# A change to a kernel

A Trainium2 kernel in raw Bass. Each change is traced through the code before it is run; then its result is given, and at the end why.

## The inputs

From the reference program:

~~~python
D_MODEL = 1024
BATCH = 1
SEQ = 256
DEPTH = 4
DEC_BATCH = 1
DEC_SEQ = 1024
PAST_LEN = 512
GRID_W = 64
N_MIXERS = 3
N_A = (DEPTH + 2) // 3
N_B = (DEPTH + 1) // 3
N_C = DEPTH // 3
BRANCH = D_MODEL
HEAD_DIM = 64
N_HEADS = BRANCH // HEAD_DIM
KV_HEADS = 4
GROUPS = N_HEADS // KV_HEADS
MLA_Q_LORA = 384
MLA_KV_LORA = 256
MLA_NOPE = 64
MLA_ROPE = 32
MLA_V = HEAD_DIM
WINDOW = 128
Q_BLOCK = 128
ROPE_THETA = 10000.0
EPS = 1e-6
NEG_INF = -1e30
MLA_IN = MLA_Q_LORA + MLA_KV_LORA + MLA_ROPE + BRANCH
GQA_IN = N_HEADS * HEAD_DIM + 2 * KV_HEADS * HEAD_DIM + BRANCH
kernel_name = "hybrid_diffusion_prefix_mla_gqa_swa_step"
F32 = jnp.float32
_drawn_inputs = setup_inputs
def setup_inputs(seed: int = 0) -> dict:
    key = jax.random.key(seed)
    ks = jax.random.split(key, 26)
    nrm = jax.random.normal
    D = D_MODEL
    return {
        "x_prompt": nrm(ks[0], (BATCH, SEQ, D), F32),
        "x_sample": nrm(ks[1], (DEC_BATCH, DEC_SEQ, D), F32),
        "cache_mla_ckv": nrm(ks[2], (DEC_BATCH, N_A, PAST_LEN, MLA_KV_LORA), F32),
        "cache_mla_kpe": nrm(ks[3], (DEC_BATCH, N_A, PAST_LEN, MLA_ROPE), F32),
        "cache_gqa_k": nrm(ks[4], (DEC_BATCH, N_B, PAST_LEN, KV_HEADS, HEAD_DIM), F32),
        "cache_gqa_v": nrm(ks[5], (DEC_BATCH, N_B, PAST_LEN, KV_HEADS, HEAD_DIM), F32),
        "cache_swa_k": nrm(ks[6], (DEC_BATCH, N_C, PAST_LEN, KV_HEADS, HEAD_DIM), F32),
        "cache_swa_v": nrm(ks[7], (DEC_BATCH, N_C, PAST_LEN, KV_HEADS, HEAD_DIM), F32),
        "c": nrm(ks[8], (DEC_BATCH, D), F32),
        "c_ctx": nrm(ks[9], (D,), F32),
        "norm_g": 1.0 + 0.1 * nrm(ks[10], (DEPTH, D), F32),
        "w_ada": 0.5 * D ** -0.5 * nrm(ks[11], (DEPTH, D, 3 * D), F32),
        "b_ada": 0.01 * nrm(ks[12], (DEPTH, 3 * D), F32),
        "w_out": BRANCH ** -0.5 * nrm(ks[13], (DEPTH, BRANCH, D), F32),
        "mla_w_in": D ** -0.5 * nrm(ks[14], (N_A, D, MLA_IN), F32),
        "mla_q_norm": 1.0 + 0.1 * nrm(ks[15], (N_A, MLA_Q_LORA), F32),
        "mla_w_uq": MLA_Q_LORA ** -0.5 * nrm(ks[16], (N_A, MLA_Q_LORA, N_HEADS * (MLA_NOPE + MLA_ROPE)), F32),
        "mla_kv_norm": 1.0 + 0.1 * nrm(ks[17], (N_A, MLA_KV_LORA), F32),
        "mla_w_ukv": MLA_KV_LORA ** -0.5 * nrm(ks[18], (N_A, MLA_KV_LORA, N_HEADS * (MLA_NOPE + MLA_V)), F32),
        "gqa_w_in": D ** -0.5 * nrm(ks[19], (N_B, D, GQA_IN), F32),
        "gqa_q_norm": 1.0 + 0.1 * nrm(ks[20], (N_B, HEAD_DIM), F32),
        "gqa_k_norm": 1.0 + 0.1 * nrm(ks[21], (N_B, HEAD_DIM), F32),
        "swa_w_in": D ** -0.5 * nrm(ks[22], (N_C, D, GQA_IN), F32),
        "swa_sink": nrm(ks[23], (N_C, N_HEADS), F32),
        "final_norm_g": 1.0 + 0.1 * nrm(ks[24], (D,), F32),
    }
def setup_inputs(seed=0):
    import zlib
    import numpy as np
    out = dict(_drawn_inputs(seed))
    spreads = {}
    factors = {'cache_mla_ckv': 8.0,
     'cache_mla_kpe': 8.0,
     'cache_gqa_k': 8.0,
     'cache_gqa_v': 8.0,
     'cache_swa_k': 6.772,
     'cache_swa_v': 5.69,
     'b_ada': 4.088,
     'mla_q_norm': 8.0,
     'gqa_q_norm': 8.0,
     'swa_sink': 8.0}
    for name, (base, spread) in spreads.items():
        noise = np.random.default_rng([zlib.crc32(name.encode()), seed]).standard_normal(out[name].shape)
        drawn = base * np.exp(spread * noise) if base else spread * noise
        out[name] = __import__('jax').numpy.asarray(drawn.astype(out[name].dtype))
    for name, factor in factors.items():
        out[name] = (out[name] * factor).astype(out[name].dtype)
    return out
~~~

## The kernel

This version passes the check below. Parts that the changes do not touch are left out, as marked.

~~~python
from contextlib import ExitStack
import numpy as np
import concourse.bass as bass
from concourse import mybir
ALU = mybir.AluOpType
ACT = mybir.ActivationFunctionType
AX = mybir.AxisListType
F32 = mybir.dt.float32
F16 = mybir.dt.float16
P = 128
BANK = 512
D = 1024
KD = D // P
LAT, CTX, PAST = 1024, 256, 512
TOK = LAT + CTX
KEYS = PAST + TOK
# ... lines 17 to 20 left out
DEPTH = 4
# ... lines 22 to 50 left out
class Program:
    def __init__(self, nc, I, O):
        self.nc, self.I, self.O = nc, I, O
# ... lines 54 to 56 left out
        sb = lambda name, shape, dt: self.top.enter_context(nc.sbuf_tensor(name, shape, dt))
# ... lines 58 to 67 left out
        self.ada = sb("ada", [P, 2, 24, 2], F32)
# ... lines 69 to 88 left out
        sb = lambda name, shape, dt: stack.enter_context(self.nc.sbuf_tensor(f"{name}_{n}", shape, dt))
# ... lines 90 to 127 left out
    def start(self, nxt, CK, cache):
        nc, I, S = self.nc, self.I, self.sem
        stack, sb, bank = self.phase()
# ... lines 131 to 144 left out
        own = sb("ada_w", [P, 2, 3, KD, P], F32)
# ... lines 146 to 165 left out
        NC = len(TOK_CHUNKS)
        parts = [(c, k) for c in range(NC) for k in range(KD)]
        def place(n):
# ... lines 169 to 172 left out
        with nc.Block() as block:
# ... lines 174 to 195 left out
            def _(act):
# ... lines 197 to 231 left out
                for src, hi, lo in splits:
                    act.activation(hi, src, ACT.Copy).then_inc(s_h.h, 1)
            @block.tensor
            def _(pe):
# ... lines 236 to 242 left out
                def group(g):
# ... lines 244 to 246 left out
                    for half in range(2):
                        for strip in range(KD // 2):
                            k = half * (KD // 2) + strip
                            ins = pe.matmul(strips[g % 2][32 * strip:32 * strip + 32, 0:3 * P], sc32[:, k],
                                            aw[g % SL][:, :, k], start=(half == 0), stop=(half == 1),
                                            skip_group_check=True)
# ... lines 253 to 282 left out
            def _(dve):
# ... lines 284 to 363 left out
                for n, (src, hi, lo) in enumerate(splits):
                    dve.wait_ge(s_h.h, s_h.base + n + 1)
                    dve.tensor_tensor(lo, src, hi, ALU.subtract).then_inc(s_l.h, 1)
# ... lines 367 to 381 left out
    def out_norm(self, layer, nxt=(), kind=None, CK=None, cache=None):
        nc, I, S = self.nc, self.I, self.sem
        final = kind is None
        stack, sb, bank = self.phase()
# ... lines 386 to 405 left out
        NC = len(TOK_CHUNKS)
        done, bank_of, last_in = (0, KD), [], {}
        SHORT = (NC - 1) * KD
        ring = [2, 3, 4, 5, 0]
# ... lines 410 to 495 left out
        with nc.Block() as block:
# ... lines 497 to 526 left out
            def _(act):
                act.preload_act_table_set(ORDER_SET)
                for c in range(NC):
                    for t in range(KD):
# ... lines 531 to 539 left out
                        if c == 1 and t == 1:
                            for src, hi, lo in splits:
                                act.wait_ge(s_ld.h, s_ld.base + 16 * len(loads))
                                act.activation(hi, src, ACT.Copy).then_inc(s_h.h, 1)
# ... lines 544 to 555 left out
            def _(dve):
                dve.tensor_scalar(gts[:], gate, 1.0 / W_SCALE, None, ALU.mult).then_inc(s_gts.h, 1)
                dve.wait_ge(s_gts.h, s_gts.base + 1)
                for c, t0, n, cond in spans:
                    for t in range(KD):
# ... lines 561 to 576 left out
                        if c == 1 and t == 2:
                            for m, (src, hi, lo) in enumerate(splits):
                                dve.wait_ge(s_h.h, s_h.base + m + 1)
                                dve.tensor_tensor(lo, src, hi, ALU.subtract).then_inc(s_l.h, 1)
# ... lines 581 to 669 left out
        for landing, source, _ in nx:
# ... lines 671 to 673 left out
        for landing, _, w in nx:
# ... lines 675 to 678 left out
        for n, (landing, _, w) in enumerate(nx):
# ... lines 680 to 690 left out
    def project(self, T, KT, weights, rhs, chunks, ring_n, groups, slots, nxt, v_weights=None, begun=False):
        nc = self.nc
        N = chunks[-1][0] + chunks[-1][1]
        stack, sb, bank = self.phase()
        S = self.sem
# ... lines 696 to 745 left out
        turn = 0
        for g in groups:
            g["last"] = g["tiles"][-1]
            for t in g["tiles"]:
# ... lines 750 to 759 left out
            turn = g["s3"] = max(turn, g["s2b"] + (1 if nrm or rope else 0))
# ... lines 761 to 788 left out
            return [zs(t) for t in g["tiles"]]
# ... lines 790 to 793 left out
        with nc.Block() as block:
            @block.sync
            def _(sp):
# ... lines 797 to 806 left out
                for t in range(turns):
# ... lines 808 to 814 left out
                    for g in posts:
                        if g["s3"] == t:
                            sp.wait_ge(s_lo.h, s_lo.base + g["after"]["lo"])
                            for what, j, rows, cols, target in g["stores"]:
                                src = (zs(g["tiles"][j]) if what == "f32" else
                                       targets(g, 0 if what == "hi" else 1)[j])
# ... lines 821 to 824 left out
            def _(act):
# ... lines 826 to 832 left out
                for t in range(-1, turns):
# ... lines 834 to 854 left out
                    if t < T:
                        g = owner[t]
                        if t >= ring_n:
# ... lines 858 to 860 left out
                            else:
                                if old.get("rope"):
                                    act.wait_ge(s_st2.h, s_st2.base + old["after"]["st2"])
                                else:
                                    act.wait_ge(s_lo.h, s_lo.base + old["after"]["lo"])
# ... lines 866 to 879 left out
                            for j, tt in enumerate(g["tiles"]):
# ... lines 881 to 901 left out
            def _(dve):
# ... lines 903 to 912 left out
                for t in range(-1, turns):
# ... lines 914 to 920 left out
                    for g in posts:
                        if g["s3"] == t:
# ... lines 923 to 925 left out
                            for j, (src, h, l) in enumerate(zip(sources(g), targets(g, 0), targets(g, 1))):
                                dve.wait_ge(s_hi.h, s_hi.base + g["before"]["hi"] + j + 1)
# ... lines 928 to 930 left out
                        for j in range(1, len(g["tiles"])):
# ... lines 932 to 939 left out
                    for g in posts:
                        if g["s2"] != t or not (g.get("norm") or g.get("rope")):
                            continue
                        if above_zero(g["before"]["lo"]):
                            dve.wait_ge(s_lo.h, s_lo.base + g["before"]["lo"])
# ... lines 945 to 952 left out
                            for j, tt in enumerate(g["tiles"]):
# ... lines 954 to 962 left out
                        za, zb = zs(g["tiles"][0])[ra], zs(g["tiles"][-1])[rb]
# ... lines 964 to 1007 left out
        s_zn.done(sum(1 for g in posts if g.get("norm") and g.get("rope")))
# ... lines 1009 to 1016 left out
    def values(self, KT, W, lhs, first_kt, cache, new_v, kind, Q, K, pro=None):
        nc = self.nc
        stack, sb, bank = self.phase()
        S = self.sem
# ... lines 1021 to 1037 left out
                entries_after[min(pro["at_tile"](k), made)].append(k)
# ... lines 1039 to 1042 left out
        with nc.Block() as block:
            @block.sync
            def _(sp):
# ... lines 1046 to 1055 left out
                if new_v is not None:
                    sp.wait_ge(s_vf.h, s_vf.base + CTX // P)
# ... lines 1058 to 1064 left out
            def _(act):
# ... lines 1066 to 1072 left out
                for n in range(made):
# ... lines 1074 to 1077 left out
                    if new_v is not None and kt >= NKT - CTX // P:
                        act.activation(vf[:, kt - NKT + CTX // P], psum(n % 2), ACT.Copy, scale=1.0 / W_SCALE
                                       ).then_inc(s_vf.h, 1)
                        act.wait_ge(s_vf.h, s_vf.base + kt - NKT + CTX // P + 1)
# ... lines 1082 to 1108 left out
            def _(pool):
                self.wait_gates(pool)
                pool.memset(K[row:row + 1, :, 1, :], MAX_UNIT).then_inc(s_row.h, 1)
# ... lines 1112 to 1135 left out
    def middle(self, layer_n, CQ, CK, Q, K, pro):
        nc, I = self.nc, self.I
        stack, sb, bank = self.phase()
        S = self.sem
        ROPES, NOPES, KEYT = 4, 8, 8
        SLOTS, DEPTH_W, LANDING, BATCH = 5, 4, 4, 5
        uq, uk, uv = I["mla_uq"][layer_n], I["mla_uk"][layer_n], I["mla_uv"][layer_n]
        QK_, KK_ = QLORA // P, KVLORA // P
# ... lines 1144 to 1155 left out
        tiles = ([("rope", r) for r in range(ROPES)] + [("nope", j) for j in range(NOPES)] + [("key", 0)]
# ... lines 1157 to 1160 left out
        units = [(t, kind, j, c0, n) for t, (kind, j) in enumerate(tiles) for c0, n in columns_of[kind]]
# ... lines 1162 to 1173 left out
        for w, t in enumerate(weighted):
            kind, j = tiles[t]
            src = {"rope": uq[j % 12], "nope": uq[(4 + j) % 12], "key": uk[j]}[kind]
            nk = KK_ if kind == "key" else QK_
            after = done_with[weighted[w - DEPTH_W]] if w >= DEPTH_W else 0
            turn = weighted[w - DEPTH_W] + 1 if w >= DEPTH_W else -1
# ... lines 1180 to 1248 left out
        with nc.Block() as block:
            @block.sync
            def _(sp):
                def load(n):
                    if above_zero(n - LANDING + 1):
                        sp.wait_ge(s_wlo.h, s_wlo.base + n - LANDING + 1)
                    _, _, src, _, nk, _, _ = pieces[n]
                    sp.dma_start(wf[:, n % LANDING, 0:nk], src).then_inc(s_wld[n % LANDING].h, 16)
# ... lines 1257 to 1261 left out
                for t in range(NT):
# ... lines 1263 to 1277 left out
                    if tiles[t][0] == "value":
                        batch = batches[batch_of(tiles[t][1])]
                        if tiles[t][1] == batch.stop - 1:
                            sp.wait_ge(s_lo.h, s_lo.base + lows_of[t])
                            for s in range(2):
                                src = staged[batch_of(tiles[t][1]) % 2][:, :, s, 0:batch.stop - batch.start]
                                sp.dma_start(self.VS[0:HEADS, :, s, batch, :].rearrange("h p t c -> p h (t c)"),
                                             src.rearrange("p h t c -> p h (t c)")
                                             ).then_inc(s_vs[batch_of(tiles[t][1]) % 2].h, 16)
# ... lines 1287 to 1292 left out
            def _(act):
                pro["act_first"](act)
                def split_hi(n):
                    _, _, _, dst, nk, after, _ = pieces[n]
# ... lines 1297 to 1300 left out
                    act.activation(dst[:, 0], wf[:, b, 0:nk], ACT.Copy, scale=W_SCALE).then_inc(s_whi.h, 1)
# ... lines 1302 to 1341 left out
            def _(dve):
                pro["dve_first"](dve)
                def split_lo(n):
                    _, _, _, dst, nk, after, _ = pieces[n]
# ... lines 1346 to 1400 left out
            def _(pool):
                self.wait_gates(pool)
                pool.memset(K[MLA_QK:MLA_QK + 1, :, 1, :], MAX_UNIT).then_inc(s_row.h, 1)
# ... lines 1404 to 1451 left out
    def load_qk(self, sp, Q, K, h, b, rope_keys=False):
# ... lines 1453 to 1455 left out
        moves = [(Q[0:MLA_QK, b, 0], q[0:MLA_QK]), (Q[0:MLA_QK, b, 1], q[MLA_QK:2 * MLA_QK]),
                 (K[0:HD, b, 0], k[0:HD]), (K[0:HD, b, 1], k[HD:2 * HD])]
        if rope_keys:
            moves += [(K[HD:MLA_QK, b, 0], self.KP_m[0:ROPE]), (K[HD:MLA_QK, b, 1], self.KP_m[ROPE:2 * ROPE])]
        for dst, src in moves:
            sp.dma_start(dst, src).then_inc(s_ld.h, 16)
    def load_q(self, sp, Q, h):
        s_lq = self.sem(f"q_landed{h % 3}")
        q = self.QS_g[h].rearrange("f r n -> (f r) n")
        for dst, src in ((Q[:, h % 3, 0], q), (Q[0:HD, h % 3, 1], q[0:HD])):
            sp.dma_start(dst, src).then_inc(s_lq.h, 16)
    def load_k(self, sp, K, kv):
        s_lk = self.sem(f"k_landed{kv % 2}")
        k = self.KS_g[kv].rearrange("f r n -> (f r) n")
        for dst, src in ((K[0:HD, kv % 2, 0], k[0:HD]), (K[HD:P, kv % 2, 0], k[0:HD]), (K[0:HD, kv % 2, 1], k[HD:P])):
            sp.dma_start(dst, src).then_inc(s_lk.h, 16)
    def attention(self, kind, Q, K, ada_layer, nxt, make_values, v_home=None, o_home=None):
        nc = self.nc
        S = self.sem
        stack, sb, bank = self.phase()
        mla, swa = kind == 0, kind == 2
        scale = (MLA_QK if mla else HD) ** -0.5
        mrow = MLA_QK if mla else HD
        wide = 3 * P + KD * 32
        VC = 2 * HD + 1
        if v_home is None:
# ... lines 1482 to 1488 stand in the diff
            rows = self.cos[:, 0:3 * P]
            sc32 = self.cos[:, 3 * P:3 * P + KD * 32].rearrange("p (k m) -> p k m", k=KD)
            A = self.ada[:, ada_layer % 2]
            ada_bias = self.par[:, self.off_b + 24 * ada_layer:self.off_b + 24 * (ada_layer + 1)]
        if swa:
            sink = self.par[:, self.par.shape[1] - 16:]
# ... lines 1495 to 1503 stand in the diff
            q0 = units[u][0]
            if not swa:
                for j in range(6):
                    steps.append((u, [(2 * j, q0, 512, 0, []), (2 * j + 1, q0, 512, 512, [])], 1024))
            else:
                for j in range(2):
                    steps.append((u, [(2 * j, q0, 512, 0, []), (2 * j + 1, q0, 512, 512, [])], 1024))
                a = q0 // P
                def local(kt, off):
                    lo, hi = max(kt - 1, a), min(kt + 1, a + 3)
                    masks = []
                    if lo == kt - 1:
                        masks.append((off, 1))
                    if hi == kt + 1:
                        masks.append((off + (hi - lo) * P, 0))
                    return (4 + kt, lo * P, (hi - lo + 1) * P, off, masks)
                full = [kt for kt in range(a, a + 4) if kt > a and kt < a + 3]
                edge = a + 4 if u == 0 else a - 1
                steps.append((u, [local(full[0], 0), local(edge, 384), local(full[1], 512)], 896))
                steps.append((u, [local(a, 0), local(a + 3, 256)], 512))
        steps.append((2, [(12, LAT, CTX, 0, []), (13, LAT, CTX, CTX, [])], 512))
        NS = len(steps)
# ... lines 1526 to 1556 stand in the diff
        stream, at_step = [[], []], [[], []]
        for b in range(2):
            for j in range(NS):
                made = [(0, e) for e in own[j]] + [(1, e) for e in ahead[j]]
                if j in out_step[b]:
                    made.append((0, ("out", out_step[b][j])))
                at_step[b].append(list(range(len(stream[b]), len(stream[b]) + len(made))))
                stream[b] += made
        count = lambda k, which: sum(e[0] in which for e in order[:k])
        last_max = [e for u in range(3) for e in maxima_of(u)[-1:]]
        nmax = [sum(e[0] == "max" and e not in last_max for e in order[:k]) for k in range(NE + 1)]
        nturn = [count(k, ("turn",)) for k in range(NE + 1)]
# ... lines 1569 to 1576 stand in the diff
            return i + b // 2, b % 2
        def items(b, j, last):
            if last and b == 1:
# ... lines 1580 to 1588 stand in the diff
        def slot(i, p):
            return (i * P2 + p) % 4
        def wait_lo(eng, i, p):
            eng.wait_ge(s_pl.h, s_pl.base + i * P2 + p + 1)
# ... lines 1593 to 1598 left out
        s_me, s_red, s_m4, s_neg, s_mr = S("max_entry"), S("max_part"), S("max_row"), S("neg_max"), S("m_in_q")
# ... lines 1600 to 1607 left out
        def q_slot(h, b):
            return b if mla else h % 3
        def k_slot(h, b):
            return b if mla else h // 4 % 2
# ... lines 1612 to 1625 left out
        def load_ada(sp, group, b):
            if ada:
# ... lines 1628 to 1631 left out
        def pairs(h, b, kt_cols, q_cols):
            if mla:
                return [(K[0:MLA_QK, b, 0, kt_cols], Q[0:MLA_QK, b, 0, q_cols]),
                        (K[0:MLA_QK, b, 0, kt_cols], Q[0:MLA_QK, b, 1, q_cols]),
                        (K[0:MLA_QK + 1, b, 1, kt_cols], Q[0:MLA_QK + 1, b, 0, q_cols])]
            ks, qs = k_slot(h, b), q_slot(h, b)
            return [(K[:, ks, 0, kt_cols], Q[:, qs, 0, q_cols]),
                    (K[0:HD + 1, ks, 1, kt_cols], Q[0:HD + 1, qs, 1, q_cols])]
        def ada_turn(pe, mb, groups):
            pe.wait_ge(s_ar.h, s_ar.base + groups)
            for r in range(3):
                ins = pe.matmul(mb[:, 2 * r:2 * r + 2], rows[:, r * P:(r + 1) * P], self.fold[:], start=True, stop=True)
            ins.then_inc(s_me.h, 1)
        def take_ada(dve, mb, group):
            out = A[:, at(group * 3, 3), :]
            dve.tensor_tensor(out, mb[:, 0:6].rearrange("p (r c) -> p r c", r=3),
                              ada_bias[:, at(group * 3, 3)].unsqueeze(2).to_broadcast([P, 3, 2]), ALU.add
                              ).then_inc(s_at.h, 1)
# ... lines 1650 to 1662 stand in the diff
                    pe.wait_ge(s_red.h, s_red.base + nmax[len(before_all)])
# ... lines 1664 to 1670 stand in the diff
            if e[0] == "out":
                u = e[1]
                pair = i if u == 0 else i - 1
                if not above_zero(pair + 1):
                    return False
                pe.wait_ge(s_og.h, s_og.base + pair * 3 + u + 1)
                return True
            pair, hb = head_of(i, b, n)
            hd, k = pair * 2 + hb, order.index(e)
            if e in last_max:
                pe.wait_ge(s_neg.h, s_neg.base + hd * 3 + turn_order[e[1]] + 1)
            elif e[0] == "max":
                pe.wait_ge(s_red.h, s_red.base + hd * NM + nmax[k + 1])
            elif e[0] == "turn":
                pe.wait_ge(s_mr.h, s_mr.base + hd * 3 + nturn[k + 1])
            elif hb == 1:
                pe.wait_ge(s_ar.h, s_ar.base + pair + 1)
            elif above_zero(pair):
                pe.wait_ge(s_at.h, s_at.base + pair)
            else:
                return False
            return True
        def turn_out(pe, mb, pair, u):
            q0, nq = units[u]
            pe.wait_ge(s_on.h, s_on.base + pair * 6 + u + 4)
            for t in range(nq // P):
                ins = pe.transpose(mb[:, t * P:(t + 1) * P], o_n[:, q0 // P + t], self.eye[:])
            ins.then_inc(s_tr.h, 1)
        def gate_out(dve, mb, pair, u):
            q0, nq = units[u]
# ... lines 1701 to 1704 left out
            dve.tensor_tensor(og[:, q0:q0 + nq], mb[:, 0:nq], G[:, q0:q0 + nq], ALU.mult).then_inc(s_og.h, 1)
        def split_out(pool, pair, u):
            q0, nq = units[u]
            n = pair * 3 + u + 1
            H = lambda c: self.H[:, c, at(pair), q0:q0 + nq].rearrange("p a n -> p (a n)")
            pool.wait_ge(s_og.h, s_og.base + n)
            pool.tensor_copy(H(0), og[:, q0:q0 + nq]).then_inc(s_oh.h, 1)
            pool.wait_ge(s_oh.h, s_oh.base + n)
            pool.tensor_tensor(H(1), og[:, q0:q0 + nq], H(0), ALU.subtract).then_inc(s_ol.h, 1)
        def emit_entry(pe, i, b, n):
            mb = entry_bank(i, b, n)
            e = stream[b][n][1]
            if e[0] == "out":
                pair = i if e[1] == 0 else i - 1
                if above_zero(pair + 1):
                    wait_bank(pe, i, b, n)
                    turn_out(pe, mb, pair, e[1])
                return
            pair, hb = head_of(i, b, n)
            hd, k = pair * 2 + hb, order.index(e)
            if k == 0:
# ... lines 1726 to 1739 stand in the diff
                    if not above_zero(pair):
                        return
                    ada_turn(pe, mb, pair)
                    return
                pe.wait_ge(s_cw.h, s_cw.base + 2)
                for half in range(2):
                    pe.wait_ge(s_la[half].h, s_la[half].base + pair * 16 + 16)
                    for strip in range(KD // 2):
                        ins = pe.matmul(mb[32 * strip:32 * strip + 32, 0:3 * P], sc32[:, half * (KD // 2) + strip, :],
                                        aw[:, half, :, strip, :], start=(half == 0), stop=(half == 1),
                                        skip_group_check=True)
            else:
                u = e[1]
                r = mb.bitcast(F16)
                pe.wait_ge(s_neg.h, s_neg.base + hd * 3 + nturn[k] + 1)
                for t in range(units[u][1] // P):
                    ins = pe.transpose(r[:, t * P:(t + 1) * P], negm[:, (3 * hb + turn_order[u]) % 2, t:t + P], ident)
            skipped = ada and hb == 0 and not above_zero(pair) and k and order[k - 1][0] == "ada"
            ins.then_inc(s_me.h, 2 if skipped else 1)
        def take_entry(dve, i, b, n):
            e = stream[b][n][1]
            if e[0] == "out":
                pair = i if e[1] == 0 else i - 1
                if above_zero(pair + 1):
                    gate_out(dve, entry_bank(i, b, n), pair, e[1])
                return
            pair, hb = head_of(i, b, n)
            hd, k = pair * 2 + hb, order.index(e)
            if e[0] == "ada" and hb == 0 and above_zero(pair):
                dve.wait_ge(s_me.h, s_me.base + hd * NE + k + 1)
                take_ada(dve, entry_bank(i, b, n), pair - 1)
            if e[0] == "ada" and hb == 1:
                if above_zero(pair):
                    dve.wait_ge(s_at.h, s_at.base + pair)
                dve.wait_ge(s_me.h, s_me.base + hd * NE + k + 1)
# ... lines 1775 to 1781 stand in the diff
            nt = units[u][1] // P
# ... lines 1783 to 1796 stand in the diff
                    dve.wait_ge(s_es.h, s_es.base + hd * 3 + o - 1)
                dve.tensor_scalar(negm[:, par, 0:nt], mb[:, 0:nt], sink_raw[:, at(hd)], -1.0 / MAX_UNIT,
                                  ALU.max, ALU.mult).then_inc(s_neg.h, 1)
            else:
                dve.tensor_scalar(negm[:, par, 0:nt], mb[:, 0:nt], -1.0 / MAX_UNIT, None, ALU.mult
                                  ).then_inc(s_neg.h, 1)
        def copy_rows(act, i, b, n):
            e = stream[b][n][1]
            if e[0] != "turn":
                return
            pair, hb = head_of(i, b, n)
            hd, k = pair * 2 + hb, order.index(e)
            u = e[1]
            q0, nq = units[u]
            o, nt = turn_order[u], nq // P
            r = entry_bank(i, b, n).bitcast(F16)
            act.wait_ge(s_me.h, s_me.base + hd * NE + k + 1)
            act.activation(Q[mrow:mrow + 1, q_slot(hd, hb), 0 if mla else 1, q0:q0 + nq], r[0:1, 0:nq], ACT.Copy
                           ).then_inc(s_mr.h, 1)
            if swa:
                act.wait_ge(s_neg.h, s_neg.base + hd * 3 + o + 1)
                if above_zero(hd - 2):
                    act.wait_ge(s_rd.h, s_rd.base + (hd - 3) * 3 + u + 1)
                act.activation(es32[:, hd % 3, u, 0:nt], negm[:, (3 * hb + o) % 2, 0:nt], ACT.Exp, scale=scale * MAX_UNIT,
                               bias=sink[:, at(hd)]).then_inc(s_es.h, 1)
# ... lines 1822 to 1824 left out
        def maxima_first(dve):
            if swa:
                self.wait_gates(dve)
                dve.tensor_scalar(sink_raw[:], sink, 1.0 / scale, None, ALU.mult).then_inc(s_raw.h, 1)
                dve.wait_ge(s_raw.h, s_raw.base + 1)
# ... lines 1830 to 1836 stand in the diff
                         copy=lambda act, k: copy_rows(act, -1, 1, before[k]),
                         pool_first=values_first, dve_first=maxima_first, act_first=rows_first))
        nx = [(self.sin[:, 0:KD * P].rearrange("p (k m) -> p k m", k=KD), nxt[0], self.w0[:, 0])]
        halves = [slice(0, KD // 2), slice(KD // 2, KD)]
        landing = [sb(f"next_w_f32_{n}", [P, KD // 2, P], F32)[:] for n in range(2 if swa else 1)]
        if not swa:
            landing.append(self.cos[:, wide:wide + KD // 2 * P].rearrange("p (k m) -> p k m", m=P))
# ... lines 1844 to 1850 left out
        if o_home is None:
# ... lines 1852 to 1856 left out
        if ada:
            aw = sb("ada_w", [P, 2, 3, KD // 2, P], F32)
        with nc.Block() as block:
# ... lines 1860 to 1901 left out
            def _(pe):
                def pv(i, p):
                    q = p % P2
                    b = q // NS
                    u, blocks, cols = steps[q % NS]
# ... lines 1907 to 1917 left out
                    for kt, q0, nq, off, _ in blocks:
                        for j in range(nq // P):
# ... lines 1920 to 1922 left out
                            pe.matmul(o, ph[:, slot(i, p), sel], V[:, b, kt, HD:VC], start=fresh, stop=False,
                                      skip_group_check=True)
                            fresh = False
                            pe.matmul(o[:, 0:HD], ph[:, slot(i, p), sel], V[:, b, kt, 0:HD], start=False, stop=False,
                                      skip_group_check=True)
                            ins = pe.matmul(o, pl[:, slot(i, p), sel], V[:, b, kt, HD:VC], start=False, stop=True,
                                            skip_group_check=True)
                    ins.then_inc(s_av.h, 1)
                def body(i, first, last):
                    for p in range(P2 + LAG):
                        if p < P2:
                            b = p // NS
                            u, blocks, cols = steps[p % NS]
                            g = i * P2 + p
                            todo = items(b, p % NS, last)
# ... lines 1938 to 1941 left out
                            for n, (kt, q0, nq, off, masks) in enumerate(blocks):
                                dst = SB[p % 2][:, off // BANK, off % BANK:off % BANK + nq]
                                ops = pairs(i * 2 + b, b, slice(kt * P, (kt + 1) * P), slice(q0, q0 + nq))
                                for m, (lhs, rhs) in enumerate(ops):
                                    scored = pe.matmul(dst, lhs, rhs, start=(m == 0),
                                                       stop=(m == len(ops) - 1),
                                                       skip_group_check=swa)
                                for m, (mo, which) in enumerate(masks):
                                    scored = pe.matmul(SB[p % 2][:, mo // BANK, mo % BANK:mo % BANK + P], negi,
# ... lines 1951 to 1965 stand in the diff
                                pe.wait_ge(s_neg.h, s_neg.base + 3 * HEADS)
                                pe.wait_ge(s_mr.h, s_mr.base + 3 * HEADS)
                                if ada:
                                    pe.wait_ge(s_ar.h, s_ar.base + KD)
                                turn_out(pe, MB[0], NB - 1, 0)
                pairs_of_heads(pe, body)
                if ada:
                    ada_turn(pe, MB[1], KD)
# ... lines 1974 to 1976 left out
                for u in range(2):
                    q0, nq = units[u]
                    if u == 1:
                        pe.wait_ge(s_og.h, s_og.base + 3 * NB - 2)
                        turn_out(pe, MB[0], NB - 1, 1)
                        if ada:
                            pe.wait_ge(s_at.h, s_at.base + KD)
                        turn_out(pe, MB[1], NB - 1, 2)
                    for k in range(KD):
                        pe.wait_ge(s_ol.h, s_ol.base + 3 * k + u + 4)
                        for m, (a, h) in enumerate(((0, 0), (0, 1), (1, 0))):
                            pe.matmul(bank[0][:, u], self.w0[:, 0, a, k], self.H[:, h, k, q0:q0 + nq],
                                      start=(k == 0 and m == 0), stop=(k == KD - 1 and m == 2))
            @block.scalar
            def _(act):
                act.preload_act_table_set(ORDER_SET)
                def take_o(i, p):
                    q = (p - LAG) % P2
                    u = steps[q % NS][0]
                    if q % NS == last_of[u]:
                        un = 3 * (q // NS) + u - (6 if p < LAG else 0)
                        nt = units[u][1] // P
# ... lines 1999 to 2026 left out
            def _(dve):
                def inverse(i, p, first):
# ... lines 2029 to 2037 left out
                    nt = units[u][1] // P
                    dve.wait_ge(s_ev.h, s_ev.base + i * 6 + un + 1)
                    den = o_raw[:, un % 2, 0:nt, HD]
                    if swa:
                        dve.wait_ge(s_den.h, s_den.base + i * 6 + un + 1)
                    dve.reciprocal(rd[:, un % 2, 0:nt], den).then_inc(s_rd.h, 1)
                def body(i, first, last):
# ... lines 2045 to 2051 stand in the diff
                            cols = steps[q % NS][2]
                            g = i * P2 + p - 1
                            dve.wait_ge(s_ph.h, s_ph.base + g + 1)
                            if above_zero(g - 3):
# ... lines 2056 to 2065 stand in the diff
                    if first:
                        self.next_lo(dve, nx)
                pairs_of_heads(dve, body)
                if ada:
                    dve.wait_ge(s_me.h, s_me.base + HEADS * NE + 1)
                    take_ada(dve, MB[1], KD - 1)
# ... lines 2072 to 2075 left out
                gate_out(dve, MB[0], NB - 1, 1)
                gate_out(dve, MB[1], NB - 1, 2)
            @block.gpsimd
            def _(pool):
                if ada:
# ... lines 2081 to 2084 left out
                def norm(i, un):
                    b, u = (un // 3) % 2, un % 3
                    q0, nq = units[u]
                    nt, n = nq // P, i * 6 + un
# ... lines 2089 to 2092 left out
                    pool.tensor_tensor(o_n[:, q0 // P:q0 // P + nt, HD * b:HD * b + HD], o_raw[:, un % 2, 0:nt, 0:HD],
                                       rd[:, un % 2, 0:nt].unsqueeze(2).to_broadcast([P, nt, HD]), ALU.mult
                                       ).then_inc(s_on.h, 1)
                def add_sink(i, un):
# ... lines 2097 to 2099 left out
                    hd, nt = i * 2 + un // 3, units[u][1] // P
                    den = o_raw[:, un % 2, 0:nt, HD]
                    pool.wait_ge(s_ev.h, s_ev.base + i * 6 + un + 1)
                    pool.wait_ge(s_es.h, s_es.base + hd * 3 + turn_order[u] + 1)
                    pool.tensor_tensor(den, den, es32[:, hd % 3, u, 0:nt], ALU.add).then_inc(s_den.h, 1)
# ... lines 2105 to 2166 left out
def build(nc, I, O):
    pr = Program(nc, I, O)
    seen = [0, 0, 0]
    off = (DEPTH + 1) * KD + DEPTH * 24
    every = slice(0, P)
    for layer, kind in enumerate(KINDS):
        n = seen[kind]
        seen[kind] += 1
        own = ExitStack()
        def head_slots():
            return (own.enter_context(nc.sbuf_tensor(f"q_slots_{layer}", [P, 2 if kind == 0 else 3, 2, TOK], F16)),
                    own.enter_context(nc.sbuf_tensor(f"k_slots_{layer}", [P, 2, 2, KEYS], F16)))
        if kind == 0:
            CK = own.enter_context(nc.sbuf_tensor(f"ckv_hilo_{n}", [P, 2, KVLORA // P, KEYS], F16))
        if kind == 0:
# ... lines 2182 to 2188 left out
            half = [slice(0, 16), slice(32, 48)]
# ... lines 2190 to 2201 left out
            Q, K = head_slots()
            def make_values(pro):
                pr.middle(n, CQ, CK, Q, K, pro)
        else:
# ... lines 2206 to 2223 left out
            Q, K = head_slots()
# ... lines 2225 to 2238 left out
def k_tiles(w):
    K, M = w.shape
# ... lines 2241 to 2244 left out
def split_pairs(w, heads, f):
    K = w.shape[0]
# ... lines 2247 to 2276 left out
    ins = {}
# ... lines 2278 to 2298 left out
        mla_in.append(k_tiles(np.concatenate([z, cq, ckv, gate], axis=1)))
# ... lines 2300 to 2328 left out
    I = {k: nc.dram_tensor("in_" + k, v.shape, F32, kind="ExternalInput").ap() for k, v in ins.items()}
# ... lines 2330 to 2343 left out
~~~

## The check

Each version is built for the chip and then run in the instruction-level simulator with its race detector on. The run must end, and the outputs must be finite and agree with the reference within bounds. A version can fail by a data race, a semaphore race, a deadlock, NaN or inf, wrong values, a read of memory that it has not written, or a refusal by the build. The simulator fills memory that was never written with NaN and refuses most reads of bytes that still belong to an earlier tile.

## Change 1, to the kernel above

~~~diff
--- before.py
+++ after.py
@@ -1482,7 +1482,7 @@
             V = sb("v_lo_hi_one", [P, 2, NKT, VC + 1], F16)
         else:
             V = v_home[:].rearrange("p s k n -> p (s k n)")[:, 0:2 * NKT * (VC + 1)].rearrange("p (b t c) -> p b t c", b=2, c=VC + 1)
-        mx = sb("max_parts", [P, 3, 4, 3], F32)
+        mx = sb("max_parts", [P, 3, 12], F32)
         negm = sb("neg_max", [P, 2, P + 4], F16)
         ada = ada_layer is not None
         if ada:
@@ -1495,9 +1495,9 @@
             es32 = sb("exp_sink", [P, 3, 3, 4], F32)
             sink_raw = sb("sink_raw", [P, HEADS], F32)
         ident, negi, mask_above, mask_below = [self.c16[:, j] for j in range(4)]
-        SB, MB = [bank[0], bank[1]], [bank[2][:, 0], bank[2][:, 1], bank[3][:, 1]]
+        SB, MB = [bank[0], bank[1]], [bank[2][:, 0], bank[2][:, 1]]
         OB = bank[3][:, 0]
-        R = len(MB)
+        PAIR, ONE = bank[2], bank[3][:, 1]
         units = [(0, 512), (512, 512), (LAT, CTX)]
         steps = []
         for u in range(2):
@@ -1526,31 +1526,31 @@
         last_of = {u: max(j for j, s in enumerate(steps) if s[0] == u) for u in range(3)}
         def maxima_of(u):
             q0, nq = units[u]
-            found = []
-            for t in range(nq // P):
-                if u == 2:
-                    found.append(("max", u, t, 0, PAST + LAT, CTX, []))
-                elif not swa:
-                    found += [("max", u, t, c, c * 512, 512, []) for c in range(3)]
-                else:
+            tiles = range(nq // P)
+            if u == 2:
+                blocks = [(t, PAST + LAT, CTX, []) for t in tiles]
+            elif not swa:
+                blocks = [(t, c * 512, 512, []) for t in tiles for c in range(3)]
+            else:
+                blocks = []
+                for t in tiles:
                     i = q0 // P + t
                     lo, hi = max(i - 1, 0), min(i + 1, LAT // P - 1)
                     masks = ([(0, 1)] if lo == i - 1 else []) + ([((hi - lo) * P, 0)] if hi == i + 1 else [])
-                    found += [("max", u, t, 0, 0, PAST, []), ("max", u, t, 1, PAST + lo * P, (hi - lo + 1) * P, masks)]
-            return found
+                    blocks += [(t, 0, PAST, []), (t, PAST + lo * P, (hi - lo + 1) * P, masks)]
+            return [("max", u, n // 2, blocks[n:n + 2]) for n in range(0, len(blocks), 2)]
         first_of = {u: min(j for j, s in enumerate(steps) if s[0] == u) for u in range(3)}
         a_, b_, c_ = maxima_of(0), maxima_of(1), maxima_of(2)
         turn = lambda u: ("turn", u)
-        parts = {0: 2 if swa else 3, 1: 2 if swa else 3, 2: 1}
-        out_step = [{4: 1, 5: 2}, {8: 0}] if swa else [{5: 1, 6: 2}, {11: 0}]
+        parts = {0: 1 if swa else 3, 1: 1 if swa else 3, 2: 1}
+        out_step = [{5: 1, 6: 2}, {8: 0}] if swa else [{7: 1, 8: 2}, {11: 0}]
         mod = [("ada",)] if ada else []
         if swa:
-            own = [b_[5:7] + c_[:1], b_[7:] + c_[1:], [turn(1)], [turn(2)], [], [], [], [], []]
-            ahead = [[], [], [], a_[:2], a_[2:4], a_[4:6], a_[6:] + b_[:1], b_[1:3] + mod, [turn(0)] + b_[3:5]]
+            own = [b_[1:2], b_[2:3], b_[3:4], [turn(1)] + c_, [turn(2)], [], [], [], []]
+            ahead = [[]] * 4 + [a_[0:1], a_[1:2], a_[2:3], a_[3:4], [turn(0)] + b_[0:1]]
         else:
-            own = [b_[6:9], b_[9:11] + c_[:1], b_[11:] + c_[1:], [turn(1)], [turn(2)]] + [[]] * 8
-            ahead = [[]] * 4 + [a_[:2], a_[2:4], a_[4:6], a_[6:8], a_[8:10], a_[10:], b_[:3], mod + b_[3:4],
-                                [turn(0)] + b_[4:6]]
+            own = [b_[1:2], b_[2:3], b_[3:4], b_[4:5], b_[5:6], [turn(1)] + c_, [turn(2)]] + [[]] * 6
+            ahead = [[]] * 6 + [a_[0:1], a_[1:2], a_[2:3], a_[3:4], a_[4:5] + mod, a_[5:6], [turn(0)] + b_[0:1]]
         order = [e for step in ahead for e in step] + [e for step in own for e in step]
         NE = len(order)
         NM = NE - 6 - ada
@@ -1569,8 +1569,6 @@
         turns = [e[1] for e in order if e[0] == "turn"]
         turn_order = {u: n for n, u in enumerate(turns)}
         ring = [(b, n) for b in range(2) for n in range(len(stream[b]))]
-        ring += [None] * (-len(ring) % R)
-        place = {bn: n for n, bn in enumerate(ring) if bn}
         before_all = [e for step in ahead for e in step]
         def head_of(i, b, n):
             b += stream[b][n][0]
@@ -1580,9 +1578,11 @@
                 return [n for n in at_step[b][j] if stream[b][n][0] == 0 and stream[b][n][1][0] != "out"]
             return at_step[b][j]
         def entry_bank(i, b, n):
-            if isinstance(i, int) and i < 0:
-                return MB[sum(d for d, e in stream[b][:n]) % 2]
-            return MB[place[b, n] % R]
+            if stream[b][n][1][0] == "max":
+                return PAIR
+            return MB[0] if isinstance(i, int) and i < 0 else ONE
+        def of_kind(b, found, *kinds):
+            return [n for n in found if stream[b][n][1][0] in kinds]
         P2 = 2 * NS
         NB = HEADS // 2
         LAG = 3
@@ -1650,13 +1650,14 @@
         def wait_bank(pe, i, b, n):
             if isinstance(i, int) and i < 0:
                 earlier = [m for m in range(n) if stream[b][m][0] == 1]
-                for m in earlier[-2::-2]:
+                for m in earlier[::-1]:
                     if wait_taken(pe, i, b, m):
                         return
                 return
-            m = place[b, n]
+            m = ring.index((b, n))
+            paired = stream[b][n][1][0] == "max"
             while True:
-                m -= R
+                m -= 1
                 if m < 0:
                     m, i = m + len(ring), i - 1
                 if isinstance(i, int) and i < 0:
@@ -1664,7 +1665,8 @@
                     pe.wait_ge(s_neg.h, s_neg.base + 1)
                     pe.wait_ge(s_mr.h, s_mr.base + sum(e[0] == "turn" for e in before_all))
                     return
-                if ring[m] is not None and wait_taken(pe, i, *ring[m]):
+                kb, kn = ring[m]
+                if (stream[kb][kn][1][0] == "max") == paired and wait_taken(pe, i, kb, kn):
                     return
         def wait_taken(pe, i, b, n):
             e = stream[b][n][1]
@@ -1726,14 +1728,15 @@
                 wait_head(pe, pair, hb)
             wait_bank(pe, i, b, n)
             if e[0] == "max":
-                _, u, t, c, k0, nk, masks = e
-                q0 = units[u][0] + t * P
+                _, u, n2, blocks = e
                 kk = MLA_QK if mla else P
-                ins = pe.matmul(mb[:, 0:nk], Q[0:kk, q_slot(hd, hb), 0, q0:q0 + P],
-                                K[0:kk, k_slot(hd, hb), 0, k0:k0 + nk],
-                                start=True, stop=True, skip_group_check=bool(masks))
-                for m, (off, which) in enumerate(masks):
-                    ins = pe.matmul(mb[:, off:off + P], negi, mask_below if which else mask_above, start=False,
+                for half, (t, k0, nk, masks) in enumerate(blocks):
+                    q0 = units[u][0] + t * P
+                    ins = pe.matmul(mb[:, half, 0:nk], Q[0:kk, q_slot(hd, hb), 0, q0:q0 + P],
+                                    K[0:kk, k_slot(hd, hb), 0, k0:k0 + nk],
+                                    start=True, stop=True, skip_group_check=bool(masks))
+                for off, which in blocks[1][3]:
+                    ins = pe.matmul(mb[:, 1, off:off + P], negi, mask_below if which else mask_above, start=False,
                                     stop=True, skip_group_check=True)
             elif e[0] == "ada":
                 if hb == 0:
@@ -1775,7 +1778,7 @@
                 dve.tensor_copy(rows, entry_bank(i, b, n)[:, 0:3 * P]).then_inc(s_ar.h, 1)
             if e[0] != "max":
                 return
-            _, u, t, c, k0, nk, masks = e
+            _, u, n2, blocks = e
             o = turn_order[u]
             par = (3 * hb + o) % 2
             dve.wait_ge(s_me.h, s_me.base + hd * NE + k + 1)
@@ -1783,14 +1786,21 @@
             if not above_zero(hd):
                 dve.wait_ge(s_nz.h, s_nz.base + 1)
             mb = entry_bank(i, b, n)
-            found = dve.tensor_reduce(mx[:, o, t, c:c + 1], mb[:, 0:nk], AX.X, ALU.max)
+            nk = blocks[1][2]
+            if swa and u < 2:
+                found = dve.tensor_reduce(mx[:, o, n2:n2 + 1], mb[:].rearrange("p b n -> p (b n)")[:, 0:PAST + nk],
+                                          AX.X, ALU.max)
+            else:
+                found = dve.tensor_reduce(mx[:, o, 2 * n2:2 * n2 + 2], mb[:, :, 0:nk], AX.X, ALU.max)
             if e not in last_max:
                 found.then_inc(s_red.h, 1)
                 return
             found.then_inc(s_m4.h, 1)
             dve.wait_ge(s_red.h, s_red.base + hd * NM + nmax[k])
             dve.wait_ge(s_m4.h, s_m4.base + hd * 6 + 2 * o + 1)
-            dve.tensor_reduce(mb[:, 0:nt], mx[:, o, 0:nt, 0:parts[u]], AX.X, ALU.max).then_inc(s_m4.h, 1)
+            mb = mb[:, 0]
+            dve.tensor_reduce(mb[:, 0:nt], mx[:, o, 0:nt * parts[u]].rearrange("p (t c) -> p t c", c=parts[u]), AX.X,
+                              ALU.max).then_inc(s_m4.h, 1)
             dve.wait_ge(s_m4.h, s_m4.base + hd * 6 + 2 * o + 2)
             if swa:
                 if above_zero(hd * 3 + o - 1):
@@ -1830,7 +1840,7 @@
         def rows_first(act):
             act.preload_act_table_set(ORDER_SET)
         before = [n for n, (d, e) in enumerate(stream[1]) if d == 1]
-        at_tile = [3, 3, 4, 5, 5, 6, 7, 7, 8, 8, 9, 9, 10, 10, 10, 10, 10] if swa else [3 + k * 2 // 5 for k in range(NE)]
+        at_tile = [4, 5, 6, 7, 9, 10] if swa else [3, 4, 5, 6, 7, 7, 8, 9, 10] if ada else [3, 4, 5, 6, 7, 8, 9, 10]
         make_values(dict(n=len(before), at_tile=lambda k: at_tile[k], load_v=lambda sp: load_v(sp, 0, 0, 0),
                          emit=lambda pe, k: emit_entry(pe, -1, 1, before[k]),
                          take=lambda dve, k: take_entry(dve, -1, 1, before[k]),
@@ -1951,15 +1961,15 @@
                                                        mask_below if which else mask_above, start=False,
                                                        stop=True, skip_group_check=True)
                                 if n == 0:
-                                    for k in todo[:1]:
+                                    for k in of_kind(b, todo, "turn", "max"):
                                         emit_entry(pe, i, b, k)
                             scored.then_inc(s_sc.h, 1)
-                            for k in todo[1:2]:
+                            for k in of_kind(b, todo, "ada"):
                                 emit_entry(pe, i, b, k)
                         if (p >= LAG or not first) and (p < P2 or last):
                             pv(i, p - LAG)
                         if p < P2:
-                            for k in todo[2:]:
+                            for k in of_kind(b, todo, "out"):
                                 emit_entry(pe, i, b, k)
                             if last and b == 1 and p % NS in out_step[1] and out_step[1][p % NS] == 0:
                                 pe.wait_ge(s_red.h, s_red.base + HEADS * NM)
@@ -2045,7 +2055,7 @@
                     for p in range(P2 + (LAG + 1 if last else 0)):
                         b = p // NS
                         found = items(b, p % NS, last) if p < P2 else []
-                        for k in found[:1]:
+                        for k in of_kind(b, found, "max"):
                             take_entry(dve, i, b, k)
                         if p <= P2 and not (first and p == 0):
                             q = (p - 1) % P2
@@ -2056,10 +2066,8 @@
                                 dve.wait_ge(s_av.h, s_av.base + g - 3)
                             dve.tensor_tensor(pl[:, g % 4, 0:cols // 2], p32[:, g % 3, 0:cols // 2], ph[:, g % 4, 0:cols // 2],
                                               ALU.subtract).then_inc(s_pl.h, 1)
-                        for k in found[1:2]:
-                            take_entry(dve, i, b, k)
                         inverse(i, p, first)
-                        for k in found[2:]:
+                        for k in of_kind(b, found, "ada", "out"):
                             take_entry(dve, i, b, k)
                         if last and NS <= p < P2 and out_step[1].get(p % NS) == 0:
                             gate_out(dve, MB[0], NB - 1, 0)
~~~

### Trace

1. The hunks in order.
- `mx` becomes `[P, 3, 12]`, the same 36 floats.
- `MB` drops to two banks. `PAIR = bank[2]` (two banks) and `ONE = bank[3][:, 1]` are named, and `R` goes.
- `maxima_of` packs two key blocks per entry. `parts`, `out_step`, `own` and `ahead` are rewritten.
- `ring` loses its padding and `place` goes. `entry_bank` chooses by kind, and `of_kind` is new.
- `wait_bank` walks back one entry at a time, and outside the `i < 0` branch only among entries of the same class.
- `emit_entry` issues two matmuls per max entry. `take_entry` reduces across two banks.
- `at_tile` is rewritten, and the PE and DVE loops select entries by kind instead of by position.

2. Bank separation. `OB` is `bank[3][:, 0]` and `ONE` is `bank[3][:, 1]`, so they are different banks. Before the main block (`i < 0`), turn entries use `MB[0]`, which is half of `PAIR`. Could b_[0] overwrite the turn's output there? The `i < 0` branch walks `earlier[::-1]` without regard to class, so b_[0] waits for turn(0) through `s_mr`, and turn(0) waits for the last a_ through `s_neg`. That closes.

3. Max entries, kinds 0 and 1. Four tiles by three chunks give 12 blocks and six entries. Entry n2 writes `mx[:, o, 2*n2:2*n2+2]`: 0..1 first, 4..5 in the middle, 10..11 last. The final reduce views 0:12 as (t c) with c=3, which is tile-major, as the blocks were built. The context unit has two blocks of 256 and one entry, which fills mx 0..1 with `parts` 1. Both shapes agree.

4. Max entries, swa. Each tile gives block 0 of 512 columns and block 1 of at most 384. The flat read `0:PAST + nk` starts at bank 0 and covers only written columns, because block 0 fills its bank. Masks occur only in block 1, and `blocks[1][3]` covers them. Reading two PSUM banks in one Vector instruction is allowed by the Trainium skill's Advanced Engine Details page. `s_me` increments on the last matmul, and matmuls complete in order.

5. Step tables, kinds 0 and 1. NS = 13. `own` has seven filled steps plus six empty, and `ahead` has six empty plus seven, so both are 13 long. At step 6 turn(2) of the current head comes before a_[0] of the next, which matches the `hd*NE + k + 1` counts. Turn(1) is issued at step 5 after b_[5] was taken at step 4, and its scores begin at step 6. `mod` sits beside a_[4], so the skipped ada entry at pair 0 is counted by a_[5] with an increment of 2. `before` has 9 entries with ada and 8 without, and `at_tile` has 9 and 8.

6. The out entries. u=1 of the previous pair: its last PV step is 11 of b=1, which runs at p=1 of the next trip, and the output turn is at step 7. For swa the last PV runs at p=2 and the turn is at 5. u=0 still comes at 11 and 8. The pair order u1, u2, u0 is kept. The tail use of `MB[0]` waits for all `s_red`, `s_neg` and `s_mr` counts, so `PAIR` is free by then.

7. Step tables, swa. NS = 9. `own` is b_[1], b_[2], b_[3], turn(1)+c_, turn(2) and four empty steps. `ahead` is four empty steps, four a_ entries, and turn(0)+b_[0]. The old line had `b_[1:3] + mod`. The new one has no `mod` anywhere in the swa branch. Does the swa layer carry modulation?

8. The call in `build` is left out, so the printed storage must decide. `self.ada` has two layer slots and `A = self.ada[:, ada_layer % 2]`. Slot 1 holds layer 1's gate until layer 1's `out_norm`, so layer 3's modulation cannot be written before that, and `out_norm(2)` prepares layer 3. The only printed signature that takes `ada_layer` is `attention`, which leaves layer 2 (swa, by `kind == 2`). The nonswa `at_tile` choice `if ada else` fits layer 3, the last, being the one without. This is an inference, since an unseen line could pass None for swa.

9. With ada set in swa, NE = 9 maxima + 3 turns = 12, of which 9 − 3 = 6 maxima increment `s_red` per head. `NM = NE - 6 - ada` gives 12 − 6 − 1 = 5. Take a_[1] of head 1, emitted at step 5. It must wait for a_[0] of head 1 through `s_red.base + hd * NM + nmax[k + 1]` = 5 + 1 = 6. Head 0 alone raises `s_red` to 6. The wait passes while VectorE may still be reading `PAIR` for a_[0].

10. Could another wait order them? PE's PV at step 5 needs only the `pl` of step 2, which VectorE finishes before its take of a_[0] at iteration 4. So no printed wait orders the TensorE write against that read. The Trainium skill's PSUM page says such an access to one bank and quadrant is a collision, with nothing arbitrated. The slack grows by one per head.

11. Further on in the same layer, `s_ar` is incremented only in `take_entry` for an ada entry, which no longer exists. `pe.wait_ge(s_ar.h, s_ar.base + KD)` at the tail would then never be met. This hang comes after the unordered access of step 9.

12. If swa has no modulation, `NM` = 6 and six `at_tile` values match six entries. Nothing else printed fails. Weighing the two, the slot argument makes modulation in the swa layer the likelier reading. The forecast is a data race on `PAIR`, met before the missing `s_ar` count stops the engines. The doubt lies in the unseen call.

Verdict before the run: it fails with a data race (chance of passing: 42 in 100).

### Result

The version failed with a data race.

~~~text
PsumBankConflict: PSUM bank conflict (core 0): PE WRITE(bank2) and the earlier DVE READ(bank2) both use PSUM bank 4, partitions 0-31, and nothing orders them: the earlier instruction is DVE instruction #1801 and engine PE is only synchronized with DVE instructions through #1799.
Prior Instruction I-40887 : DVE TensorReduce wait:S[s_max_entry]>=559 out=[dt.float32@max_parts_11_set:[[36, 128], [1, 1]]] in=[dt.float32@bank2_set:[[1024, 128], [1, 768]]] op=AluOpType.max axis=AxisListType.X  update:S[s_max_part]++1
Current Instruction I-34445 :  PE Matmult wait:S[s_max_part]>=326 out=[dt.float32@bank2_set:[[1024, 128], [1, 512]]] in=[dt.float16@k_slots_2_set:[[7168, 128], [1, 512]], dt.float16@q_slots_2_set+2688:[[7680, 128], [1, 128]]] start_tensor_calc=True stop_tensor_calc=True tile_size=(128, 128) tile_position=(0, 0) 
~~~

## Trying a fix

Step 9 found it: `max_parts_11_set` at offset 0 is a_[0] of head 1, read by DVE, and the Matmult is a_[1]. Without `mod`, `NM` is 5, so 320 + 5 + 1 = 326, a count that head 0's six increments already reach. Restoring `mod` makes it 327.

~~~diff
--- before.py
+++ after.py
@@ -1548,5 +1548,5 @@
         if swa:
             own = [b_[1:2], b_[2:3], b_[3:4], [turn(1)] + c_, [turn(2)], [], [], [], []]
-            ahead = [[]] * 4 + [a_[0:1], a_[1:2], a_[2:3], a_[3:4], [turn(0)] + b_[0:1]]
+            ahead = [[]] * 4 + [a_[0:1], a_[1:2], a_[2:3], a_[3:4] + mod, [turn(0)] + b_[0:1]]
         else:
             own = [b_[1:2], b_[2:3], b_[3:4], b_[4:5], b_[5:6], [turn(1)] + c_, [turn(2)]] + [[]] * 6
@@ -1841,5 +1841,5 @@
             act.preload_act_table_set(ORDER_SET)
         before = [n for n, (d, e) in enumerate(stream[1]) if d == 1]
-        at_tile = [4, 5, 6, 7, 9, 10] if swa else [3, 4, 5, 6, 7, 7, 8, 9, 10] if ada else [3, 4, 5, 6, 7, 8, 9, 10]
+        at_tile = [4, 5, 6, 7, 7, 9, 10] if swa else [3, 4, 5, 6, 7, 7, 8, 9, 10] if ada else [3, 4, 5, 6, 7, 8, 9, 10]
         make_values(dict(n=len(before), at_tile=lambda k: at_tile[k], load_v=lambda sp: load_v(sp, 0, 0, 0),
                          emit=lambda pe, k: emit_entry(pe, -1, 1, before[k]),
~~~

`NE` becomes 13 and `NM` 6, matching six `s_red` increments per head, and `s_ar` again reaches `KD`. The ada entry has a step after both early out entries and before turn(0), which waits for its take on `ONE`. Head 0's turn(0) increments `s_me` by 2. `before` and `at_tile` both have seven entries. The remaining risk is a left-out wait that depends on the ada position, or a later fault in layer 2 or 3 that the race hid. Chance of passing: 84 in 100.

The patched version passed the check.

The run confirms that one ada entry restores the count and that nothing behind the race fails the check; the patched version was not run on a chip. The patch cures the fault and gives up nothing of the change, neither the paired maxima nor an overlap. No run tested the two hunks apart: the extra `at_tile` value serves the ada entry of `before`, and placing `mod` beside `a_[3:4]` is not proven to be the only position that works.

## Why change 1 failed

The deciding rule is the code's: `NM` must equal the `s_red` increments per head, because `wait_taken` multiplies it by `hd`. The formula takes off one entry whenever `ada` is set, so the table has to contain that entry. Before the change `b_[1:3] + mod` supplied it, and `NM` was 22 − 6 − 1 = 15, the 18 maxima less the 3 in `last_max`.

A chip could be harmed: the Trainium skill's PSUM page says a TensorE write and a VectorE read on one bank and quadrant at the same time are not arbitrated, and the read mostly returns wrong data.

The trace in hindsight. Step 9 decided it, with the exact pair of instructions.

Step 6 is false in "For swa the last PV runs at p=2", said of u=1. Its last swa step is 7, so q = 16, and with `LAG` 3 the PV runs at p=1. The value 2 belongs to u=2, and the turn at 5 is late enough for either. Its claim that the tail waits for all `s_red` counts is also false in this layer: `HEADS * NM` is 80, while 96 are made. The full `s_neg` count, `3 * HEADS`, is what leaves `PAIR` free there.

Step 8 rested on the left-out call and inferred modulation in the swa layer. The result settles that: without modulation the wait would count 6 per head, so step 12's doubt falls away.

Step 11's unmet `s_ar` count was never reached in the failing run. The patched version lacks that fault, since its ada entries raise `s_ar` once per pair, 8 in all.

To carry over. When a rewritten schedule table drops an entry kind, recount every per-head constant derived from the table, here `NM` against the real `s_red` increments, at the second head, where a short count first lets a wait pass early.
